# A change to a kernel

A Trainium2 kernel in Tile. Each change is traced through the code before it is run; then its result is given, and at the end why.

## The inputs

From the reference program:

~~~python
D_MODEL = 1024
BATCH = 1
SEQ = 256
DEPTH = 2
MIX_WIDTH = 2 * D_MODEL
HEAD_DIM = 128
HGRN_WIDTH = MIX_WIDTH // 2
NSA_WIDTH = MIX_WIDTH - HGRN_WIDTH
HGRN_HEADS = HGRN_WIDTH // HEAD_DIM
NSA_HEADS = NSA_WIDTH // HEAD_DIM
NSA_KV_GROUPS = 2
NSA_HEADS_PER_GROUP = NSA_HEADS // NSA_KV_GROUPS
KV_WIDTH = NSA_KV_GROUPS * HEAD_DIM
N_BRANCHES = 3
HGRN_CHUNK = 64
CMP_BLOCK = 32
CMP_STRIDE = 16
SEL_BLOCK = 64
N_SELECT = 16
WINDOW = 512
Q_BLOCK = 128
ROPE_THETA = 500000.0
ROT_DIM = HEAD_DIM // 4
NORM_EPS = 1e-6
FORCE_SCORE = 1e4
IN_SPLITS = (HGRN_WIDTH, HGRN_WIDTH, HGRN_WIDTH, HGRN_WIDTH,
             NSA_WIDTH, KV_WIDTH, KV_WIDTH, KV_WIDTH, KV_WIDTH, KV_WIDTH, KV_WIDTH,
             NSA_HEADS * N_BRANCHES, NSA_WIDTH)
IN_COLS = sum(IN_SPLITS)
kernel_name = "hgrn2_nsa_parallel_hybrid"
_drawn_inputs = setup_inputs
def setup_inputs(seed: int = 0) -> dict:
    key = jax.random.key(seed)
    k = jax.random.split(key, 16)
    def nrm(kk, shape, scale):
        return jax.random.normal(kk, shape, jnp.float32) * scale
    L, D = CMP_BLOCK, HEAD_DIM
    return {
        "x": nrm(k[0], (BATCH, SEQ, D_MODEL), 1.0),
        "pre_norm": 1.0 + nrm(k[1], (DEPTH, D_MODEL), 0.02),
        "post_norm": 1.0 + nrm(k[2], (DEPTH, D_MODEL), 0.02),
        "w_in": nrm(k[3], (DEPTH, D_MODEL, IN_COLS), D_MODEL ** -0.5),
        "hgrn_lb_logits": nrm(k[4], (DEPTH, HGRN_WIDTH), 0.5),
        "hgrn_out_norm": 1.0 + nrm(k[5], (DEPTH, HEAD_DIM), 0.02),
        "cmp_pos_k": nrm(k[6], (DEPTH, L, D), 0.1),
        "cmp_w1_k": nrm(k[7], (DEPTH, L * D, D), (L * D) ** -0.5),
        "cmp_b1_k": nrm(k[8], (DEPTH, D), 0.01),
        "cmp_w2_k": nrm(k[9], (DEPTH, D, D), D ** -0.5),
        "cmp_pos_v": nrm(k[10], (DEPTH, L, D), 0.1),
        "cmp_w1_v": nrm(k[11], (DEPTH, L * D, D), (L * D) ** -0.5),
        "cmp_b1_v": nrm(k[12], (DEPTH, D), 0.01),
        "cmp_w2_v": nrm(k[13], (DEPTH, D, D), D ** -0.5),
        "w_out": nrm(k[14], (DEPTH, MIX_WIDTH, D_MODEL), MIX_WIDTH ** -0.5),
    }
def setup_inputs(seed=0):
    import zlib
    import numpy as np
    out = dict(_drawn_inputs(seed))
    spreads = {}
    factors = {'cmp_pos_k': 8.0, 'cmp_b1_k': 64.0, 'cmp_b1_v': 8.0}
    for name, (base, spread) in spreads.items():
        noise = np.random.default_rng([zlib.crc32(name.encode()), seed]).standard_normal(out[name].shape)
        drawn = base * np.exp(spread * noise) if base else spread * noise
        out[name] = __import__('jax').numpy.asarray(drawn.astype(out[name].dtype))
    for name, factor in factors.items():
        out[name] = (out[name] * factor).astype(out[name].dtype)
    return out
~~~

## The kernel

This version passes the check below. Parts that the changes do not touch are left out, as marked.

~~~python
import heapq
import numpy as np
from contextlib import ExitStack
import concourse.bass as bass
import concourse.tile as tile
import concourse.bacc as bacc
from concourse import mybir
from concourse.bass_utils import run_bass_kernel_spmd
F32 = mybir.dt.float32
F32R = mybir.dt.float32r
U8 = mybir.dt.uint8
BF = mybir.dt.bfloat16
AF = mybir.ActivationFunctionType
OP = mybir.AluOpType
AX = mybir.AxisListType
D = 1024
T = 256
DEPTH = 2
HD = 128
NH = 8
G = 2
KT = D // 128
NT = T // 128
NCMP = 15
RH = 16
EPS = 1e-6
NEG = -1e30
C_HQ, C_HF, C_HI, C_HZ, C_NQ = 0, 1024, 2048, 3072, 4096
C_KC, C_KS, C_KW, C_NG, C_NZ = 5120, 5632, 6144, 6656, 6680
SCALE = HD ** -0.5
LEVELS = (1, 2, 4, 8, 16, 32)
CTW = 544
SAFE = 1e-35
UW = 1072
RING = 8
LAG = 6.0
CS = (0.0, 3.0)
CP = (2.0, 3.0)
# ... lines 39 to 41 left out
LQ = 4.0
LK = 8.0
LH = 10.0
PW = 7.0
PS = 48.0
def shape_tables():
    def rope(pos, scale):
        inv = np.float32(500000.0) ** (np.float32(-2.0) * np.arange(RH, dtype=np.float32) / np.float32(32))
        ang = pos.astype(np.float32)[:, None] * inv.astype(np.float32)[None, :]
        c = np.cos(ang.astype(np.float64)).astype(np.float32)
        s = np.sin(ang.astype(np.float64)).astype(np.float32)
        return np.concatenate([c, c, -s, s], axis=1) * np.float32(scale)
    t = np.arange(T)
    j = np.arange(128)
    parts = [np.eye(128, dtype=np.float32)]
    for scale in (SCALE, 1.0):
        r = rope(t, scale)
        parts.append(r[:128])
        parts.append(r[128:])
    e = 16 * np.arange(NCMP) + 31
    rc = np.zeros((128, 64), np.float32)
    rc[:NCMP] = rope(e, 1.0)
    parts.append(rc)
    for a in range(NT):
        cm = np.where(e[None, :] <= (a * 128 + j)[:, None], 0.0, NEG)
        parts.append(np.concatenate([cm, np.full((128, 1), NEG / 10)], axis=1).astype(np.float32))
    sel = np.zeros((128, 2, 30), np.float32)
    for part in range(2):
        for a in range(2):
# ... lines 71 to 73 left out
            sel[34 * part + 32 + a, a, :] = 1.0
    parts.append(sel.reshape(128, 60))
    f = np.concatenate(parts, axis=1).astype(np.float32)
    f = np.ascontiguousarray(np.pad(f, ((0, 0), (0, CTW - f.shape[1]))))
    causal = np.where(j[None, :] <= j[:, None], 0.0, NEG).astype(np.float32)
# ... lines 79 to 81 left out
    for b in LEVELS:
        tt = np.concatenate([np.arange(x + b, x + 2 * b) for x in range(0, 128, 2 * b)])
        ms.append((j[:, None] // (2 * b) == tt[None, :] // (2 * b)) & (j[:, None] % (2 * b) < b))
    m = np.ascontiguousarray(np.concatenate(ms, axis=1).astype(np.float32))
    return f, f2, m
def build(ctx, tc, A, out):
    nc = tc.nc
    V, S, P = nc.vector, nc.scalar, nc.tensor
    cp = ctx.enter_context(tc.tile_pool(name="cp", bufs=1))
    wp = ctx.enter_context(tc.tile_pool(name="wp", bufs=1))
    sp = ctx.enter_context(tc.tile_pool(name="sp", bufs=2))
    pp = ctx.enter_context(tc.tile_pool(name="pp", bufs=1, space=bass.MemoryType.PSUM))
    def bank(tag, bufs):
        return pp.tile([128, 512], F32, name="ps_" + tag, tag=tag, bufs=bufs)
    def mmb():
        return bank("mm", 3)
    def sb_():
        return bank("s", 2)
    def tb():
        return bank("t", 2)
    def ob():
        return bank("o", 1)
    clock, heap, count = [0.0], [], [0]
    def later(lag, fn, ch):
        heapq.heappush(heap, (clock[0] + lag, count[0], ch, fn))
        count[0] += 1
    def tick(us):
        clock[0] += us
        while heap and heap[0][0] <= clock[0]:
            heapq.heappop(heap)[3]()
    def flush(*chs):
        while any(h[2] in chs for h in heap):
            due = min(h for h in heap if h[2] in chs)
            heap.remove(due)
            heapq.heapify(heap)
            due[3]()
    def quad(a, g, dt):
        return wp.tile([128, 4, 128], dt, name="q%d%d" % (a, g), tag="q%d%d" % (a, g), bufs=1)
    def slot(tag, dt=F32):
        return wp.tile([128, 1088 if tag in ("N0", "N1") else 1024], dt, name="s" + tag, tag=tag, bufs=1)
    def small(shape, nm, bufs=2):
        return sp.tile(shape, F32, name=nm, tag=nm, bufs=bufs)
    dp = ctx.enter_context(tc.tile_pool(name="dp", bufs=1, space=bass.MemoryType.DRAM))
    xs = dp.tile([T, D], F32, name="xs")
    def load_x(l, tiles=range(NT), parts=1):
        src = A["x"][0] if l == 0 else xs
        r = []
        n = D // parts
        for a in tiles:
            t = slot("B%d" % (2 + a))[:, :D]
            for q in range(parts):
                nc.sync.dma_start(out=t[:, q * n:(q + 1) * n], in_=src[a * 128:(a + 1) * 128, q * n:(q + 1) * n])
            r.append(t)
        return r
    def load_bc(tag, src, l):
        g = slot(tag)[:, :D]
        nc.sync.dma_start(out=g, in_=src[l:l + 1, :].to_broadcast([128, D]))
        return [g[:, 0:512], g[:, 512:1024]]
    def in_group(l, c0, n):
        w = A["w_in"][l].rearrange("(k p) n -> p k n", p=128)
        return [(w[:, 2 * u:2 * u + 2, c0:c0 + n], (2, n)) for u in range(KT // 2)]
    def in_pairs(l, c0):
        w = A["w_in"][l].rearrange("(k p) n -> p k n", p=128)
        return [(w[:, 4 * u:4 * u + 4, c0 + 256 * h:c0 + 256 * h + 256], (4, 256)) for h in range(2) for u in range(2)]
    def cmp_units(l, nm):
        w = A[nm][l].rearrange("(a r d) o -> d r a o", a=2, r=16)
        return [(w[:, 4 * u:4 * u + 4], (4, 2, 128)) for u in range(4)]
    def out_units(l):
        w = A["w_out"][l].rearrange("(k p) n -> p k n", p=128)
        return [(w[:, k, :], (D,)) for k in range(2 * KT)]
    plan = []
    for l in range(DEPTH):
        plan += in_group(l, C_NQ, 512) + in_group(l, C_NQ + 512, 512)
        plan += in_pairs(l, C_HF) + in_pairs(l, C_HF + 512)
# ... lines 156 to 162 left out
    class Ring:
        def __init__(self):
            self.made, self.taken, self.used = [], 0, 0
            self.split, self.lag = [], 0.0
        def convert(self, n):
            while len(self.split) < n:
                raw, hi, lo, shaped = self.made[len(self.split)]
                S.copy(out=hi, in_=raw)
                V.tensor_tensor(out=lo, in0=raw, in1=hi.bitcast(F32), op=OP.subtract)
                self.split.append((shaped(hi), shaped(lo)))
        def fill(self, n=RING):
            while len(self.made) < min(len(plan), self.used + n):
# ... lines 175 to 177 left out
                raw = wp.tile([128, UW], F32, name="raw", tag="raw", bufs=3)[:, :w]
                hi = wp.tile([128, UW], F32R, name="whi", tag="whi", bufs=RING)[:, :w]
                lo = wp.tile([128, UW], F32R, name="wlo", tag="wlo", bufs=RING)[:, :w]
                def shaped(t, dims=dims):
                    if len(dims) == 3:
                        return t.rearrange("p (a b c) -> p a b c", a=dims[0], b=dims[1])
                    if len(dims) == 2:
                        return t.rearrange("p (a b) -> p a b", a=dims[0])
                    return t
                if len(dims) == 3:
                    for a in range(dims[1]):
                        nc.sync.dma_start(out=shaped(raw)[:, :, a, :], in_=src[:, :, a, :])
                else:
                    nc.sync.dma_start(out=shaped(raw), in_=src)
                self.made.append((raw, hi, lo, shaped))
                if self.lag:
                    later(self.lag, lambda n=len(self.made): self.convert(n), "w")
                else:
                    self.convert(len(self.made))
        def take(self, n):
            self.convert(self.taken + n)
            r = self.split[self.taken:self.taken + n]
            assert len(r) == n
            self.taken += n
            return r
        def done(self, n):
            self.used += n
            self.fill()
    ct = cp.tile([128, CTW], F32, name="ct")
# ... lines 207 to 212 left out
    cm3 = cp.tile([128, 384], BF, name="cm3")
    posh = cp.tile([128, 128], F32R, name="posh")
    posl = cp.tile([128, 128], F32R, name="posl")
    colT = cp.tile([128, 32], F32, name="colT")
    lb = cp.tile([128, 2, NH], F32, name="lb")
    w2 = cp.tile([128, 2, 128], F32, name="w2")
    eps_t = cp.tile([128, 1], F32, name="eps_t")
    eps_w = cp.tile([128, 1], F32, name="eps_w")
    pat = cp.tile([128, 1024], U8, name="pat")
    mask64 = cp.tile([128, 128], U8, name="mask64")
    fl = cp.tile([128, DEPTH * 2], F32, name="fl")
    act3 = cp.tile([128, G, 96], F32, name="act3")
    pcs = cp.tile([128, 4, 96], F32, name="pcs")
    ATt = cp.tile([128, 2048], F32, name="ATt")
    AT = [ATt[:, 1024 * i:1024 * (i + 1)].rearrange("p (x t) -> p x t", x=8) for i in range(2)]
    kTh = cp.tile([128, G, 528], F32R, name="kTh")
    kTl = cp.tile([128, G, 528], F32R, name="kTl")
    def consts():
        nc.sync.dma_start(out=ct, in_=A["ct"])
    def consts2():
        rows = sp.tile([128, 128], F32, name="rows", tag="st", bufs=2)
        prow = sp.tile([128, 128], F32, name="prow", tag="st", bufs=2)
        m2 = sp.tile([128, 256], F32, name="m2", tag="st", bufs=2)
# ... lines 236 to 253 left out
        V.tensor_copy(out=posh, in_=ps[:, 0:128])
        V.tensor_tensor(out=posl, in0=ps[:, 0:128], in1=posh.bitcast(F32), op=OP.subtract)
        V.tensor_copy(out=colT, in_=ps[:, 128:160])
        V.tensor_copy(out=mask64, in_=m2[:, 128:256])
        V.tensor_copy(out=cm3[:, 128:256], in_=m2[:, 0:128])
        lower_bound()
    def lower_bound():
# ... lines 261 to 264 left out
        V.tensor_tensor(out=m, in0=z0, in1=z1, op=OP.max)
        V.tensor_tensor(out=e[:, 0, :], in0=z0, in1=m, op=OP.subtract)
        V.tensor_tensor(out=e[:, 1, :], in0=z1, in1=m, op=OP.subtract)
        S.activation(out=e, in_=e, func=AF.Exp)
        V.tensor_tensor(out=s, in0=e[:, 0, :], in1=e[:, 1, :], op=OP.add)
        V.reciprocal(out=s, in_=s)
        V.tensor_tensor(out=e, in0=e, in1=s[:, None, :].to_broadcast([128, 2, NH]), op=OP.mult)
        V.tensor_tensor(out=s, in0=e[:, 0, :], in1=e[:, 1, :], op=OP.add)
        V.tensor_tensor(out=s, in0=s, in1=e[:, 0, :], op=OP.subtract)
        V.tensor_scalar(out=lb[:, 0, :], in0=s, scalar1=0.0, scalar2=None, op0=OP.max)
        V.tensor_scalar(out=lb[:, 1, :], in0=lb[:, 0, :], scalar1=-1.0, scalar2=1.0, op0=OP.mult, op1=OP.add)
    Hhi = cp.tile([128, NT, KT, 128], F32R, name="Hhi")
    Hlo = cp.tile([128, NT, KT, 128], F32R, name="Hlo")
    N = [None, None]
    qlo = cp.tile([128, NT, NH, 128], F32R, name="qlo")
    Qh, OT = {}, {}
    vhi = cp.tile([128, NT, 2, T], F32R, name="vhi")
    vlo = cp.tile([128, NT, 2, T], F32R, name="vlo")
    vcs = cp.tile([128, G, HD], F32R, name="vcs")
    gt = cp.tile([128, NT, NH, 3], F32, name="gt")
    def rstd_of(ss, n, width, nm):
        r = small([128, width], nm)
        S.activation(out=r, in_=ss, func=AF.Sqrt, bias=eps_t, scale=1.0 / n)
        V.reciprocal(out=r, in_=r)
        return r
    def norm_in(xa, a, gpre, tag, lag):
        h = slot(tag)[:, :D]
        ss = small([128, 2], "ss")
        for q in range(2):
            S.activation(out=h[:, q * 512:(q + 1) * 512], in_=xa[:, q * 512:(q + 1) * 512], func=AF.Square,
                         accum_out=ss[:, q:q + 1])
        V.tensor_tensor(out=ss[:, 0:1], in0=ss[:, 0:1], in1=ss[:, 1:2], op=OP.add)
        r = rstd_of(ss[:, 0:1], D, 1, "r1")
        for q in range(2):
            V.scalar_tensor_tensor(out=h[:, q * 512:(q + 1) * 512], in0=xa[:, q * 512:(q + 1) * 512], scalar=r,
                                   in1=gpre[q], op0=OP.mult, op1=OP.mult)
        def turn_h():
            for q in range(2):
                ps = tb()
                for k in range(4):
                    P.transpose(out=ps[:, k * 128:(k + 1) * 128],
                                in_=h[:, (4 * q + k) * 128:(4 * q + k + 1) * 128], identity=ident)
                hi = Hhi[:, a, 4 * q:4 * q + 4, :].rearrange("p k t -> p (k t)")
                lo = Hlo[:, a, 4 * q:4 * q + 4, :].rearrange("p k t -> p (k t)")
                S.copy(out=hi, in_=ps)
                V.tensor_tensor(out=lo, in0=ps, in1=hi.bitcast(F32), op=OP.subtract)
        if lag:
            later(lag, turn_h, "n")
        else:
            turn_h()
    def mm_a(ps, un, u, a, c, n):
        for i in range(2):
            k = 2 * u + i
            hh, hl = Hhi[:, a, k, :], Hlo[:, a, k, :]
            wh, wl = (t[:, i, c:c + n] for t in un)
            P.matmul(out=ps, lhsT=hh, rhs=wh, start=k == 0, stop=False)
            P.matmul(out=ps, lhsT=hh, rhs=wl, start=False, stop=False)
            P.matmul(out=ps, lhsT=hl, rhs=wh, start=False, stop=k == KT - 1)
        tick(6 * n / 2400.0)
    def mm_b(ps, un, u, c):
        for i in range(4):
            k = 4 * u + i
            hh, hl = Hhi[:, :, k, :], Hlo[:, :, k, :]
            wh, wl = (t[:, i, c:c + 128] for t in un)
            P.matmul(out=ps, lhsT=wh, rhs=hh, start=k == 0, stop=False)
            P.matmul(out=ps, lhsT=wh, rhs=hl, start=False, stop=False)
            P.matmul(out=ps, lhsT=wl, rhs=hh, start=False, stop=k == KT - 1)
            if i % 2:
                tick(6 * 256 / 2400.0)
    def rope(dst, src, tab, n, scale, rows=128):
        t = small([128, n, 32], "rt%d" % n)[:rows]
        S.activation(out=dst[:, :, 32:], in_=src[:, :, 32:], func=AF.Copy, scale=scale)
        c = tab[:rows, None, 0:32].to_broadcast([rows, n, 32])
        s0 = tab[:rows, None, 32:48].to_broadcast([rows, n, 16])
        s1 = tab[:rows, None, 48:64].to_broadcast([rows, n, 16])
        V.tensor_tensor(out=t, in0=src[:, :, 0:32], in1=c, op=OP.mult)
        V.tensor_tensor(out=dst[:, :, 0:16], in0=src[:, :, 16:32], in1=s0, op=OP.mult)
        V.tensor_tensor(out=dst[:, :, 16:32], in0=src[:, :, 0:16], in1=s1, op=OP.mult)
        V.tensor_tensor(out=dst[:, :, 0:32], in0=dst[:, :, 0:32], in1=t, op=OP.add)
    def a_pair(ring, evac, lag):
        units, ps = [], {}
        for n in range(8 + lag):
            for a, i in ((0, n), (1, n - lag)):
                if not 0 <= i < 8:
                    continue
                if a == 0:
# ... lines 351 to 359 left out
    def b_group(ring, evac):
        for hp in range(2):
            un = ring.take(2)
            ps = mmb()
            for i in range(2):
                for u in range(2):
                    mm_b(ps[:, i * 256:(i + 1) * 256], un[u], u, i * 128)
                    if i:
                        ring.done(1)
            evac(hp, ps)
    def nq_evac(a, g, ps):
        st = sp.tile([128, 4, 128], F32, name="st", tag="st", bufs=2)
        rope(st, ps.rearrange("p (h d) -> p h d", h=4), rope_q[a], 4, SCALE)
        def turn_q():
            tp = tb()
            for h in range(4):
                P.transpose(out=tp[:, h * 128:(h + 1) * 128], in_=st[:, h, :], identity=ident)
            Qh[a, g] = quad(a, g, F32R)
            hi = Qh[a, g].rearrange("p h t -> p (h t)")
            lo = qlo[:, a, 4 * g:4 * g + 4, :].rearrange("p h t -> p (h t)")
            S.copy(out=hi, in_=tp)
            V.tensor_tensor(out=lo, in0=tp, in1=hi.bitcast(F32), op=OP.subtract)
        later(LQ, turn_q, "q")
    def nz(ring):
        for g in range(2):
            held = []
            def evac(hp, ps):
                held.append(ps)
                if hp == 0:
                    return
                flush("a%d" % g)
                for i in range(2):
                    z = small([128, 512], "st")
                    S.activation(out=z, in_=held[i], func=AF.Silu)
                    for a in range(NT):
                        ov = OT[a, g][:, 2 * i:2 * i + 2, :]
                        V.tensor_tensor(out=ov, in0=z.rearrange("p (h a t) -> p h a t", h=2, a=2)[:, :, a], in1=ov,
                                        op=OP.mult)
                if g:
                    S.activation(out=eps_w, in_=z[:, 0:1], func=AF.Sqrt, bias=eps_t, scale=0.0)
            b_group(ring, evac)
    def nsplit():
        for a in range(NT):
            for g in range(2):
                zv = OT[a, g]
                hi, lo = Hhi[:, a, 4 * g:4 * g + 4, :], Hlo[:, a, 4 * g:4 * g + 4, :]
                S.copy(out=hi, in_=zv)
                V.tensor_tensor(out=lo, in0=zv, in1=hi.bitcast(F32), op=OP.subtract)
    def kcvc(l, ring):
        kcs = []
        def evac(i, ps):
            KC = slot("N%d" % i, F32R).rearrange("p (r c) -> p r c", c=68)
            src = ps.rearrange("p (g m r) -> p g m r", g=2, r=16)
            hi = KC[:, :, 0:32].rearrange("p r (g m) -> p g m r", g=2)
            lo = KC[:, :, 34:66].rearrange("p r (g m) -> p g m r", g=2)
            for g in range(G):
                S.copy(out=hi[:, g], in_=src[:, g])
                V.tensor_tensor(out=lo[:, g], in0=src[:, g], in1=hi[:, g].bitcast(F32), op=OP.subtract)
            for c0, p_ in ((32, posh), (66, posl)):
                pv = p_[:, (2 * i + l) * 32:(2 * i + l + 1) * 32].rearrange("p (a r) -> p r a", a=2)
                V.tensor_copy(out=KC[:, :, c0:c0 + 2], in_=pv.bitcast(F32))
            kcs.append(KC)
        b_group(ring, evac)
        return kcs
    def compress(l, i, ring, KC):
        un = ring.take(4)
        yp = sb_()
        for r in range(16):
            wh, wl = (t[:, r % 4].rearrange("p a o -> p (a o)") for t in un[r // 4])
            P.matmul(out=yp[0:68, 0:256], lhsT=KC[:, r, :], rhs=wh, start=r == 0, stop=False)
            P.matmul(out=yp[0:68, 0:256], lhsT=KC[:, r, :], rhs=wl, start=False, stop=r == 15)
            if r % 4 == 3:
                ring.done(1)
# ... lines 433 to 435 left out
        S.copy(out=ys[0:68], in_=yp[0:68, 0:256])
        def sums():
            y1 = tb()
            for a in range(2):
                P.matmul(out=y1[:, 0:30], lhsT=ys[0:68, a * 128:(a + 1) * 128], rhs=sel[0:68, a, :],
                         start=a == 0, stop=a == 1)
            S.activation(out=act, in_=y1[:, 0:30], func=AF.Silu, bias=colT[:, 2 * i + l:2 * i + l + 1])
            if i:
                S.activation(out=eps_w, in_=act[:, 0:1], func=AF.Exp, scale=0.0)
                a3 = act3.rearrange("p g (c n) -> p g c n", c=3)
                S.copy(out=a3[:, :, :, 0:NCMP], in_=act.rearrange("p (g n) -> p g n", g=2)[:, :, None, :]
                       .to_broadcast([128, 2, 3, NCMP]))
            later(L2[i], second, "c")
        def second():
            y2 = tb()
            n = 96 if i else NCMP
            for g in range(G):
                lhs = act3[:, g, :] if i else act[:, g * 15:(g + 1) * 15]
                P.matmul(out=y2[0:n, g * 128:(g + 1) * 128], lhsT=lhs, rhs=w2[:, i, :], start=True, stop=True)
            y2v = y2[0:n, 0:256].rearrange("p (g d) -> p g d", g=2)
            if i:
# ... lines 457 to 459 left out
            kst = sp.tile([128, 2, 128], F32, name="kst", tag="st", bufs=2)
            rope(kst[0:NCMP], y2v, rope_c, 2, 1.0, NCMP)
            def third():
                tp = tb()
                for g in range(G):
                    P.transpose(out=tp[:, g * 128:g * 128 + NCMP], in_=kst[0:NCMP, g, :],
                                identity=ident[0:NCMP, 0:NCMP])
                split_k(256, NCMP, tp.rearrange("p (g n) -> p g n", g=4)[:, 0:2, 0:NCMP])
            later(L3, third, "c")
        later(L1[i], sums, "c")
    def split_k(o, n, src):
        S.copy(out=kTh[:, :, o:o + n], in_=src)
        V.tensor_tensor(out=kTl[:, :, o:o + n], in0=src, in1=kTh[:, :, o:o + n].bitcast(F32), op=OP.subtract)
    KOFF = ((128, 0), (272, 400))
    def keys(a, br, ps):
        kst = sp.tile([128, 2, 128], F32, name="kst", tag="st", bufs=2)
        rope(kst, ps.rearrange("p (g d) -> p g d", g=2), rope_k[a], 2, 1.0)
        def turn_k():
            tp = tb()
            for g in range(G):
                P.transpose(out=tp[:, g * 128:(g + 1) * 128], in_=kst[:, g, :], identity=ident)
            o = KOFF[br][a]
            split_k(o, 128, tp[:, 0:256].rearrange("p (g t) -> p g t", g=2))
        later(LK, turn_k, "k")
    def vals(a, br, ps):
        hi, lo = vhi[:, a, br, :], vlo[:, a, br, :]
        S.copy(out=hi, in_=ps)
        V.tensor_tensor(out=lo, in0=ps, in1=hi.bitcast(F32), op=OP.subtract)
    def kv_s(ring):
        un = ring.take(4)
        for a in range(NT):
            ps = mmb()
            for u in range(4):
                mm_a(ps, un[u], u, a, 0, 512)
                if a:
                    ring.done(1)
            keys(a, 0, ps[:, 0:256])
            vals(a, 0, ps[:, 256:512])
    def kv_w(ring):
        un = ring.take(4)
        for a in range(NT):
# ... lines 501 to 509 left out
            vals(a, 1, ps[:, 0:256])
            S.activation(out=gt[:, a].rearrange("p h b -> p (h b)"), in_=ps[:, 256:280], func=AF.Sigmoid)
    def attend(a, g):
        nk = a + 1
# ... lines 514 to 519 left out
        def scores(i):
            if i % per == 0:
                tag = (("N2",), ("N3", "B4"), ("B2",), ("B3", "B4"))[2 * g + a][i // per]
                box["P"] = slot(tag).rearrange("p (i b t) -> p i b t", i=per, b=2)
            Pm.append(box["P"][:, i % per])
            ps = sb_()
            qh, ql = Qh[a, g][:, i, :], qlo[:, a, 4 * g + i, :]
            def qk(out, k0, k1):
                P.matmul(out=out, lhsT=qh, rhs=kTh[:, g, k0:k1], start=True, stop=False)
                P.matmul(out=out, lhsT=qh, rhs=kTl[:, g, k0:k1], start=False, stop=False)
                P.matmul(out=out, lhsT=ql, rhs=kTh[:, g, k0:k1], start=False, stop=True)
            if a == 0:
                qk(ps[:, 0:272], 128, 400)
                sb = [ps[:, 0:128], ps[:, 144:272]]
                mk = [cm3[:, 128:256]] * 2
                cm = ps[:, 128:144]
            else:
                flush("k")
                qk(ps[:, 0:272], 0, 272)
# ... lines 539 to 542 left out
                cm = ps[:, 256:272]
            V.tensor_tensor(out=pc[:, i, :], in0=cm, in1=cmask[a], op=OP.add)
            for b in range(2):
                V.tensor_tensor_reduce(out=sb[b], in0=sb[b], in1=mk[b], scale=-1.0, scalar=3e38, op0=OP.add,
                                       op1=OP.min, accum_out=nm[:, i, b:b + 1])
            for b in range(2):
                S.activation(out=Pm[i][:, b, :], in_=sb[b], func=AF.Exp, bias=nm[:, i, b:b + 1], scale=-1.0,
                             accum_out=sm[:, i, 1 + b:2 + b])
        def cmp_exp():
            m = small([128, 4], "cm")
            V.tensor_reduce(out=m, in_=pc, axis=AX.X, op=OP.max)
            V.tensor_tensor(out=pc, in0=pc, in1=m[:, :, None].to_broadcast([128, 4, 16]), op=OP.subtract)
            S.activation(out=pc, in_=pc, func=AF.Exp)
        def coefs():
            V.tensor_reduce(out=sm[:, :, 0], in_=pc, axis=AX.X, op=OP.add)
            V.tensor_scalar(out=sm, in0=sm, scalar1=1e-30, scalar2=None, op0=OP.max)
            V.reciprocal(out=sm, in_=sm)
            V.tensor_tensor(out=sm, in0=sm, in1=gt[:, a, 4 * g:4 * g + 4, :], op=OP.mult)
            V.tensor_tensor(out=pc, in0=pc, in1=sm[:, :, 0:1].to_broadcast([128, 4, 16]), op=OP.mult)
# ... lines 562 to 569 left out
        def turn_c():
            box["pcT"] = sp.tile([128, 512], F32R, name="pcT", tag="st", bufs=2)
            tp = tb()
            for h in range(4):
                P.transpose(out=tp[0:96, h * 128:(h + 1) * 128], in_=pcs[:, h, :], identity=ident)
            S.copy(out=box["pcT"][0:96], in_=tp[0:96])
        def turn_p(turn, hp, k):
            PT = slot("%s%d" % ("NB"[g], turn % 2), F32R)[:, 0:1024].rearrange("p (x y) -> p x y", x=2)
            kp = nk - 1 - k
            tp = tb()
            for b in range(2):
                c = (kp if b == 0 else k) * 128
                for i in range(2):
                    P.transpose(out=tp[:, (b * 2 + i) * 128:(b * 2 + i + 1) * 128],
                                in_=Pm[2 * hp + i][:, b, c:c + 128], identity=ident)
            S.copy(out=PT[:, 0, :], in_=tp)
            V.tensor_tensor(out=PT[:, 1, :], in0=tp, in1=PT[:, 0, :].bitcast(F32), op=OP.subtract)
            PTs[hp, k] = PT
        def values(hp, k):
# ... lines 589 to 592 left out
            PT = PTs.pop((hp, k))
            if k == 0:
                P.matmul(out=oh, lhsT=vcs[0:96, g, :], rhs=box["pcT"][0:96, hp * 256:(hp + 1) * 256],
                         start=True, stop=False)
            for b in range(2):
                ph, pl = (PT[:, z, b * 256:(b + 1) * 256] for z in range(2))
                vh, vl = (t[:, k, b, g * 128:(g + 1) * 128] for t in (vhi, vlo))
                P.matmul(out=oh, lhsT=vh, rhs=ph, start=False, stop=False)
                P.matmul(out=oh, lhsT=vh, rhs=pl, start=False, stop=False)
                P.matmul(out=oh, lhsT=vl, rhs=ph, start=False, stop=(k == nk - 1 and b == 1))
            if (hp, k) == (1, nk - 1):
                OT[a, g] = quad(a, g, F32)
                S.copy(out=OT[a, g], in_=box["o"].rearrange("p (h t) -> p h t", h=4))
        soft = [lambda i=i: scores(i) for i in range(4)] + [cmp_exp, coefs]
        steps = [(hp, k) for hp in range(2) for k in range(nk)]
        late = [lambda: turn_p(0, *steps[0]), turn_c]
        for n, st in enumerate(steps):
            if n + 1 < len(steps):
                late.append(lambda m=n + 1: turn_p(m, *steps[m]))
            late.append(lambda m=n: values(*steps[m]))
        return soft, late
    def attention(wait, span):
# ... lines 615 to 617 left out
        for a, g in order + [(None, None)]:
            soft, late = attend(a, g) if a is not None else ([], [])
            ch = "a%d" % g if g is not None else None
            n = max(len(soft), len(prev))
            for i in range(n):
                if i < len(soft):
                    seq.append((1.0 if prev else 1.6, ch, soft[i]))
                if i < len(prev):
                    seq.append((1.0,) + prev[i])
            prev = [(ch, f) for f in late]
        step = span / sum(w for w, ch, f in seq)
# ... lines 629 to 631 left out
    HT = (("A0", "A1", "A2", "A3"), ("B0", "B1", "B2", "B3"))
    def hgrn_fk(l, c, ring, F, K, scaled):
        def evac(hp, ps):
            s = slice(hp * 512, hp * 512 + 512)
            S.activation(out=F[:, s], in_=ps, func=AF.Sigmoid)
            S.activation(out=K[:, s], in_=ps, func=AF.Sigmoid, scale=-1.0)
            if l > 0:
                for i in range(2):
                    h = 4 * c + 2 * hp + i
                    s1 = slice(hp * 512 + i * 256, hp * 512 + (i + 1) * 256)
                    S.activation(out=F[:, s1], in_=F[:, s1], func=AF.Identity, scale=lb[:, 1, h:h + 1],
                                 bias=lb[:, 0, h:h + 1])
                    if scaled:
                        V.tensor_scalar(out=K[:, s1], in0=K[:, s1], scalar1=lb[:, 1, h:h + 1], scalar2=None,
                                        op0=OP.mult)
        b_group(ring, evac)
    def hgrn_fast(l, c, ring):
        F, C, K, Q = (slot(t)[:, 0:1024] for t in HT[c])
        hgrn_fk(l, c, ring, F, K, False)
        fs = small([128, 8, 2, 2], "fs")
        ce = small([128, 8, 2, 2], "ce")
# ... lines 653 to 673 left out
        def forward():
            V.tensor_copy(out=fs.rearrange("p u x y -> p (u x y)"), in_=Fb[:, :, 0])
            V.memset(Fb[:, :, 0:1], 0.0)
            V.tensor_tensor_scan(out=C, data0=F, data1=pat, initial=0.0, op0=OP.mult, op1=OP.add)
        def ends():
            V.tensor_copy(out=ce.rearrange("p u x y -> p (u x y)"), in_=Cb[:, :, 31])
# ... lines 680 to 686 left out
            V.tensor_scalar(out=rc, in0=gc, scalar1=SAFE, scalar2=None, op0=OP.max)
            V.reciprocal(out=rc, in_=rc)
            okb = ok[:, :, None].to_broadcast([128, 8, 2])
            V.tensor_tensor(out=km[:, :, :, 1], in0=rc[:, 1], in1=okb, op=OP.mult)
# ... lines 691 to 697 left out
        def backward():
            V.tensor_tensor_scan(out=Q[:, 0:1023][:, ::-1], data0=F[:, 1:1024][:, ::-1],
                                 data1=K1[:, 1:1024][:, ::-1], initial=kf[:, 31:32], op0=OP.mult, op1=OP.add)
        def scale():
            V.tensor_tensor(out=K, in0=K, in1=Q, op=OP.mult)
        def refs():
            V.tensor_copy(out=base[:, :, :, 0], in_=fs[:, :, :, 0])
            V.tensor_tensor(out=base[:, :, :, 1], in0=fs[:, :, :, 0], in1=gc[:, 0], op=OP.mult)
            V.tensor_tensor(out=p64, in0=base[:, :, :, 1], in1=ce[:, :, :, 1], op=OP.mult)
            V.tensor_copy(out=mx[:, :, 0, :], in_=b4[:, :, 1, 0, :])
            V.tensor_tensor(out=mx[:, :, 1, :], in0=b4[:, :, 1, 1, :],
                            in1=p4[:, :, 1, 0:1].to_broadcast([128, 4, 2]), op=OP.mult)
            V.tensor_tensor(out=kx[:, :, 0], in0=c4[:, :, 0, 0, 1], in1=p4[:, :, 0, 1], op=OP.mult)
            V.tensor_copy(out=kx[:, :, 1], in_=c4[:, :, 0, 1, 1])
        def lower_keys():
            K4 = K.rearrange("p (h a x t) -> p h a x t", h=4, a=2, x=2)
            V.tensor_tensor(out=k64.rearrange("p (u t) -> p u t", u=8),
                            in0=K.rearrange("p (u x t) -> p u x t", u=8, x=2)[:, :, 0, :],
                            in1=ce[:, :, 0, 1:2].to_broadcast([128, 8, 64]), op=OP.mult)
            V.tensor_tensor(out=kxt.rearrange("p (h x t) -> p h x t", h=4, x=2), in0=K4[:, :, 0],
                            in1=kx[:, :, :, None].to_broadcast([128, 4, 2, 64]), op=OP.mult)
        for i, f in enumerate((forward, ends, backward, scale, refs, lower_keys)):
            later(CS[c] + CP[c] * i, f, "p%d" % c)
        def rest():
            flush("p%d" % c)
            def q_evac(hp, ps):
                s = slice(hp * 512, hp * 512 + 512)
                V.tensor_tensor(out=Q[:, s], in0=ps, in1=C[:, s], op=OP.mult)
# ... lines 726 to 728 left out
            V.tensor_tensor(out=q64.rearrange("p (u y t) -> p u y t", u=8, y=2),
                            in0=Q.rearrange("p (u x y t) -> p u x y t", u=8, x=2, y=2)[:, :, 1],
                            in1=base[:, :, 1, :, None].to_broadcast([128, 8, 2, 32]), op=OP.mult)
            V.tensor_tensor(out=qx.rearrange("p (h b t) -> p h b t", h=4, b=4),
                            in0=Q5[:, :, 1].rearrange("p h x y t -> p h (x y) t"),
                            in1=mx.rearrange("p h x y -> p h (x y)")[:, :, :, None].to_broadcast([128, 4, 4, 32]),
                            op=OP.mult)
            V.tensor_tensor(out=Qh[:, :, 0, :], in0=Qh[:, :, 0, :], in1=rf[:, :, None].to_broadcast([128, 16, 32]),
                            op=OP.mult)
            def block(hp):
                ps = sb_()
                for i in range(4):
                    b = 4 * hp + i
                    P.matmul(out=ps[:, i * 128:(i + 1) * 128], lhsT=K[:, b * 128:(b + 1) * 128],
                             rhs=Q[:, b * 128:(b + 1) * 128], start=True, stop=True)
                V.copy_predicated(out=AT[c][:, 4 * hp:4 * hp + 4, :],
                                  mask=mask64[:, None, :].to_broadcast([128, 4, 128]),
                                  data=ps.rearrange("p (i t) -> p i t", i=4))
            def level64():
                ps = sb_()
                for b in range(8):
                    P.matmul(out=ps[0:64, b * 64:(b + 1) * 64], lhsT=k64[:, b * 64:(b + 1) * 64],
                             rhs=q64[:, b * 64:(b + 1) * 64], start=True, stop=True)
                S.copy(out=AT[c][0:64, :, 64:128], in_=ps[0:64].rearrange("p (u t) -> p u t", u=8))
            for i, f in enumerate((lambda: block(0), lambda: block(1), level64, lambda: cross(kxt, qx, 128, c))):
                later(LH + 1.5 * i, f, "h%d" % c)
        return rest
    AXs = [None]
    def cross(kt, qt, st, c):
        ps = sb_()
        for i in range(4):
            P.matmul(out=ps[:, i * 128:(i + 1) * 128], lhsT=kt[:, i * st:i * st + 128],
                     rhs=qt[:, i * st:i * st + 128], start=True, stop=True)
        if c == 0:
            AXs[0] = slot("A3")
        S.copy(out=AXs[0][:, c * 512:(c + 1) * 512], in_=ps)
    def hgrn_general(l, c, ring, lm):
        Pf, qd, KS, QP = (slot(t)[:, 0:1024] for t in HT[c])
        hgrn_fk(l, c, ring, Pf, KS, True)
        def rest():
            def q_evac(hp, ps):
                s = slice(hp * 512, hp * 512 + 512)
                S.copy(out=qd[:, s], in_=ps)
                V.tensor_tensor(out=QP[:, s], in0=ps, in1=Pf[:, s], op=OP.mult)
            b_group(ring, q_evac)
            for hp in range(2):
                ps = sb_()
                for i in range(4):
                    b = 4 * hp + i
                    P.matmul(out=ps[:, i * 128:(i + 1) * 128], lhsT=KS[:, b * 128:(b + 1) * 128],
                             rhs=qd[:, b * 128:(b + 1) * 128], start=True, stop=True)
                V.tensor_tensor(out=AT[c][:, 4 * hp:4 * hp + 4, :], in0=ps.rearrange("p (i t) -> p i t", i=4),
                                in1=ident[:, None, :].to_broadcast([128, 4, 128]), op=OP.mult)
            for li, B in enumerate(LEVELS + (64,)):
                ps = sb_()
                nb = 64 // B
                qv = QP.rearrange("p (x two b) -> p x two b", two=2, b=B)
                kv_ = KS.rearrange("p (x two b) -> p x two b", two=2, b=B)
                pv = Pf.rearrange("p (x two b) -> p x two b", two=2, b=B)[:, :, :, 0:1]
                ms = 64 if B == 64 else 128
                for b in range(8):
                    P.matmul(out=ps[0:ms, b * 64:(b + 1) * 64].rearrange("p (x b) -> p x b", b=B),
                             lhsT=KS[:, b * 128:b * 128 + ms], rhs=qv[:, b * nb:(b + 1) * nb, 1, :],
                             start=True, stop=True)
                av = AT[c].rearrange("p x (n two b) -> p x n two b", two=2, b=B)[:, :, :, 1, :]
                pv4 = ps.rearrange("p (x n b) -> p x n b", x=8, b=B)
                if B == 64:
                    V.tensor_copy(out=av[0:64], in_=pv4[0:64])
                else:
                    mk = lm[:, li * 64:(li + 1) * 64].rearrange("p (n b) -> p n b", b=B)
                    V.copy_predicated(out=av, mask=mk[:, None].to_broadcast([128, 8, nb, B]), data=pv4)
                n = 1024 // (2 * B)
                V.tensor_tensor(out=qv[:, :, 1, :], in0=qv[:, :, 1, :], in1=pv[:, :, 0, :].to_broadcast([128, n, B]),
                                op=OP.mult)
                V.tensor_tensor(out=kv_[:, :, 0, :], in0=kv_[:, :, 0, :], in1=pv[:, :, 1, :].to_broadcast([128, n, B]),
                                op=OP.mult)
                if B < 64:
                    V.tensor_tensor(out=pv[:, :, 0, :], in0=pv[:, :, 0, :], in1=pv[:, :, 1, :], op=OP.mult)
            cross(KS, QP[:, 128:], 256, c)
        return rest
    def hgrn_o(l, vi):
        ax = AXs[0].rearrange("p (c i t) -> p c i t", c=2, i=4)
        ss = small([128, NT, 8], "hss")
        sq = slot("A2")
        def mix(a, c):
            o = sb_()
            for i in range(4):
                os_ = o[:, i * 128:(i + 1) * 128]
                h = 4 * c + i
                vs = slice(h * 128, (h + 1) * 128)
                if a:
                    P.matmul(out=os_, lhsT=ax[:, c, i, :], rhs=vi[0][:, vs], start=True, stop=False)
                P.matmul(out=os_, lhsT=AT[c][:, 2 * i + a, :], rhs=vi[a][:, vs], start=a == 0, stop=True)
            ov = AT[c].rearrange("p (i x) t -> p i x t", x=2)[:, :, a, :]
            S.copy(out=ov, in_=o.rearrange("p (i t) -> p i t", i=4))
            for i in range(4):
                S.activation(out=sq[:, i * 128:(i + 1) * 128], in_=ov[:, i, :], func=AF.Square,
                             accum_out=ss[:, a, 4 * c + i:4 * c + i + 1])
        def norm():
            r = small([128, NT, 8], "hr")
            S.activation(out=r, in_=ss, func=AF.Sqrt, bias=eps_t, scale=1.0 / HD)
            V.reciprocal(out=r, in_=r)
            rs[0] = r
        rs = [None]
        for n, (a, c) in enumerate(((0, 0), (0, 1), (1, 0), (1, 1))):
            later(3.0 + 1.5 * n, lambda a=a, c=c: mix(a, c), "o")
        later(9.5, norm, "o")
        return rs
    def hi(ring):
        flush("h0", "h1")
        vi = [slot("A0"), slot("A1")]
        def evac(a, g, ps):
            S.copy(out=vi[a][:, g * 512:(g + 1) * 512], in_=ps)
        a_pair(ring, evac, 3)
        return vi
    def hz(l, ring, rs):
        held = {}
        def evac(a, c, ps):
            held[a, c] = ps
            if c == 0:
                return
            flush("o", "a0")
            N[a] = [slot("N%d" % (2 * a + i), F32R)[:, 0:1024].rearrange("p (k t) -> p k t", k=NH) for i in range(2)]
            zg = slot("A2")
            for c in range(2):
                S.activation(out=zg[:, c * 512:(c + 1) * 512], in_=held[a, c], func=AF.Silu)
            for c in range(2):
                og = sp.tile([128, 4, 128], F32, name="og", tag="st", bufs=2)
                for i in range(4):
                    V.scalar_tensor_tensor(out=og[:, i, :], in0=AT[c][:, 2 * i + a, :],
                                           scalar=rs[0][:, a, 4 * c + i:4 * c + i + 1],
                                           in1=zg[:, (4 * c + i) * 128:(4 * c + i + 1) * 128],
                                           op0=OP.mult, op1=OP.mult)
                later(2.5 + 1.5 * c, lambda c=c, og=og: turn_o(a, c, og), "u")
        def turn_o(a, c, og):
            tp = tb()
            for i in range(4):
                P.transpose(out=tp[:, i * 128:(i + 1) * 128], in_=og[:, i, :], identity=ident)
            hi_, lo_ = (t[:, 4 * c:4 * c + 4, :].rearrange("p k t -> p (k t)") for t in N[a])
            gn = colT[:, 4 + l:5 + l]
            S.activation(out=hi_, in_=tp, func=AF.Copy, scale=gn)
            V.scalar_tensor_tensor(out=lo_, in0=tp, scalar=gn, in1=hi_.bitcast(F32), op0=OP.mult, op1=OP.subtract)
        a_pair(ring, evac, 8)
    def mm_o(ps, hi, lo, un, c, first, last):
        c0, n = c
        wh, wl = (t[:, c0:c0 + n] for t in un)
        P.matmul(out=ps, lhsT=hi, rhs=wh, start=first, stop=False)
        P.matmul(out=ps, lhsT=hi, rhs=wl, start=False, stop=False)
        P.matmul(out=ps, lhsT=lo, rhs=wh, start=False, stop=last)
        tick(3 * n / 2400.0)
    HALF = ((0, 512), (512, 512))
    LAST = ((0, 512), (512, 256), (768, 256))
    def finish(l, a, y, xa, gpost, gpre, parts):
        last = l == DEPTH - 1
        yn = slot("A%d" % (2 * a))[:, :D]
        sq = small([128, 512], "st")
        ss = small([128, 3], "yss")
        n = len(parts)
        for i, (c0, w) in enumerate(parts):
            S.activation(out=sq[:, 0:w], in_=y[i], func=AF.Square, accum_out=ss[:, i:i + 1])
            if i == 1:
                V.tensor_tensor(out=ss[:, 0:1], in0=ss[:, 0:1], in1=ss[:, 1:2], op=OP.add)
            V.tensor_tensor(out=yn[:, c0:c0 + w], in0=y[i], in1=gpost[:, c0:c0 + w], op=OP.mult)
        if n == 3:
            V.tensor_tensor(out=ss[:, 0:1], in0=ss[:, 0:1], in1=ss[:, 2:3], op=OP.add)
        r = rstd_of(ss[:, 0:1], D, 1, "r1")
        for c0, w in parts:
            s = slice(c0, c0 + w)
            V.scalar_tensor_tensor(out=xa[:, s], in0=yn[:, s], scalar=r, in1=xa[:, s], op0=OP.mult, op1=OP.add)
            dst = out[0] if last else xs
            nc.sync.dma_start(out=dst[a * 128:(a + 1) * 128, s], in_=xa[:, s])
        if not last:
            norm_in(xa, a, gpre, "A%d" % (2 * a + 1), 8.0 if a == 0 else 0)
    def out_proj(l, ring):
        xr = load_x(l)
        gpost = slot("B1")[:, :D]
        nc.sync.dma_start(out=gpost, in_=A["post_norm"][l:l + 1, :].to_broadcast([128, D]))
        gpre = load_bc("B0", A["pre_norm"], l + 1) if l + 1 < DEPTH else None
        y = [[mmb(), mmb()], [mmb(), ob()]]
        parts = [HALF, HALF]
        if l == DEPTH - 1:
            parts[1] = LAST
            tail = sb_()
            y[1] = [y[1][0], y[1][1][:, 0:256], tail[:, 0:256]]
        for k in range(8):
            un = ring.take(1)[0]
            for a in range(NT):
                for c, p in enumerate(parts[a]):
                    mm_o(y[a][c], N[a][0][:, k, :], N[a][1][:, k, :], un, p, k == 0, False)
            ring.done(1)
        un = ring.take(8)
        for a in range(NT):
            if a == 0 or l == DEPTH - 1:
                order = [(k, c) for c in range(len(parts[a])) for k in range(8)]
            else:
                order = [(k, c) for k in range(8) for c in range(2)]
            for k, c in order:
                mm_o(y[a][c], Hhi[:, a, k, :], Hlo[:, a, k, :], un[k], parts[a][c], False, k == 7)
                if a == 1 and c == len(parts[a]) - 1:
                    ring.done(1)
            finish(l, a, y[a], xr[a], gpost, gpre, parts[a])
    def layers(general):
        ring = Ring()
        lm = None
        if not general:
            V.memset(eps_t, EPS)
            S.activation(out=eps_w, in_=eps_t, func=AF.Sqrt)
        grow = slot("B0")[0:1, :D]
        ones = slot("B4")[0:1, 0:128]
        V.memset(ones, 1.0)
        nc.sync.dma_start(out=grow, in_=A["pre_norm"][0:1, :])
        xr = load_x(0, (0,), 2)
        gpre = [mmb(), mmb()]
        for q in range(2):
            P.matmul(out=gpre[q], lhsT=ones, rhs=grow[:, q * 512:(q + 1) * 512], start=True, stop=True)
        if general:
            lf = slot("B1")[:, 0:384]
            lm = pat[:, 0:384]
            nc.sync.dma_start(out=lf, in_=A["lm"])
            V.tensor_copy(out=lm, in_=lf)
        else:
            consts()
        ring.fill(2)
        norm_in(xr[0], 0, gpre, "A1", 0)
        xr += load_x(0, (1,), 1)
        ring.fill(4)
        norm_in(xr[1], 1, gpre, "A3", 0)
        ring.fill()
        ring.lag = LAG
        if not general:
            consts2()
        for l in range(DEPTH):
            a_pair(ring, nq_evac, 8 if l else 4)
            rests = []
            for c in range(2):
                if general:
                    rests.append(hgrn_general(l, c, ring, lm))
                else:
                    if l and c == 0:
                        nc.gpsimd.memset(ATt, 0.0)
                    rests.append(hgrn_fast(l, c, ring))
            for i, nm in enumerate(("cmp_w2_k", "cmp_w2_v")):
                nc.sync.dma_start(out=w2[:, i, :], in_=A[nm][l])
            kcs = kcvc(l, ring)
            kv_w(ring)
            compress(l, 0, ring, kcs[0])
            kv_s(ring)
            compress(l, 1, ring, kcs[1])
            flush("q")
            attention(PW, PS)
            for c in range(2):
                rests[c]()
            vi = hi(ring)
            rs = hgrn_o(l, vi)
            hz(l, ring, rs)
            nz(ring)
            flush("a0", "a1", "o", "u")
            if l == DEPTH - 1 and not general:
                decide()
            nsplit()
            out_proj(l, ring)
            flush("n")
    fi = cp.tile([1, 1], mybir.dt.int32, name="fi")
    def decide():
        fm = small([128, 1], "fm", 1)
        f1 = small([1, 1], "f1", 1)
        V.tensor_reduce(out=fm, in_=fl, axis=AX.X, op=OP.min)
        ps = tb()
        P.transpose(out=ps[0:1, 0:128], in_=fm, identity=ident)
        V.tensor_reduce(out=f1, in_=ps[0:1, 0:128], axis=AX.X, op=OP.min)
        V.tensor_scalar(out=fi, in0=f1, scalar1=SAFE, scalar2=None, op0=OP.is_lt)
    layers(False)
    v = nc.values_load(fi[0:1, 0:1], min_val=0, max_val=1,
                       skip_runtime_bounds_check_because="a comparison gives 0 or 1")
    with tc.If(v > 0, preferred_fallthrough_block=False):
        layers(True)
_INS = ["x", "pre_norm", "post_norm", "w_in", "hgrn_lb_logits", "hgrn_out_norm", "cmp_pos_k", "cmp_w1_k", "cmp_b1_k",
        "cmp_w2_k", "cmp_pos_v", "cmp_w1_v", "cmp_b1_v", "cmp_w2_v", "w_out"]
def kernel(**inputs):
    nc = bacc.Bacc("TRN2", target_bir_lowering=False, num_devices=1)
    arrays = {n: np.ascontiguousarray(inputs[n]) for n in _INS}
    arrays["ct"], arrays["ct2"], arrays["lm"] = shape_tables()
    A = {n: nc.dram_tensor("in_" + n, a.shape, mybir.dt.from_np(a.dtype), kind="ExternalInput").ap()
         for n, a in arrays.items()}
    out = nc.dram_tensor("out_x", (1, T, D), F32, kind="ExternalOutput").ap()
    with tile.TileContext(nc) as tc, ExitStack() as ctx:
        build(ctx, tc, A, out)
    r = run_bass_kernel_spmd(nc, [{"in_" + n: a for n, a in arrays.items()}], core_ids=[0])
    return r.results[0]["out_x"]
~~~

## The check

Each version is built for the chip and then run in the instruction-level simulator with its race detector on. The run must end, and the outputs must be finite and agree with the reference within bounds. A version can fail by a data race, a semaphore race, a deadlock, NaN or inf, wrong values, a read of memory that it has not written, or a refusal by the build. The simulator fills memory that was never written with NaN and refuses most reads of bytes that still belong to an earlier tile. Tile gives a tile its slot at its first write; tiles of one tag take their slots in the order in which the code first writes them, while other ready work may be reordered; a deadlock over slots is found when the kernel is built.

## Change 1, to the kernel above

~~~diff
--- before.py
+++ after.py
@@ -886,12 +886,13 @@
         n = len(parts)
         for i, (c0, w) in enumerate(parts):
             S.activation(out=sq[:, 0:w], in_=y[i], func=AF.Square, accum_out=ss[:, i:i + 1])
-            if i == 1:
-                V.tensor_tensor(out=ss[:, 0:1], in0=ss[:, 0:1], in1=ss[:, 1:2], op=OP.add)
+            if i:
+                V.tensor_tensor(out=ss[:, 0:1], in0=ss[:, 0:1], in1=ss[:, i:i + 1], op=OP.add)
+            if i == n - 1:
+                r = small([128, 1], "r1")
+                S.activation(out=r, in_=ss[:, 0:1], func=AF.Sqrt, bias=eps_t, scale=1.0 / D)
             V.tensor_tensor(out=yn[:, c0:c0 + w], in0=y[i], in1=gpost[:, c0:c0 + w], op=OP.mult)
-        if n == 3:
-            V.tensor_tensor(out=ss[:, 0:1], in0=ss[:, 0:1], in1=ss[:, 2:3], op=OP.add)
-        r = rstd_of(ss[:, 0:1], D, 1, "r1")
+        V.reciprocal(out=r, in_=r)
         for c0, w in parts:
             s = slice(c0, c0 + w)
             V.scalar_tensor_tensor(out=xa[:, s], in0=yn[:, s], scalar=r, in1=xa[:, s], op0=OP.mult, op1=OP.add)
@@ -926,6 +927,8 @@
                 mm_o(y[a][c], Hhi[:, a, k, :], Hlo[:, a, k, :], un[k], parts[a][c], False, k == 7)
                 if a == 1 and c == len(parts[a]) - 1:
                     ring.done(1)
+            if a == 1 and l == DEPTH - 1:
+                return lambda: finish(l, a, y[a], xr[a], gpost, gpre, parts[a])
             finish(l, a, y[a], xr[a], gpost, gpre, parts[a])
     def layers(general):
         ring = Ring()
@@ -986,8 +989,9 @@
             if l == DEPTH - 1 and not general:
                 decide()
             nsplit()
-            out_proj(l, ring)
+            last = out_proj(l, ring)
             flush("n")
+        return last
     fi = cp.tile([1, 1], mybir.dt.int32, name="fi")
     def decide():
         fm = small([128, 1], "fm", 1)
@@ -997,11 +1001,13 @@
         P.transpose(out=ps[0:1, 0:128], in_=fm, identity=ident)
         V.tensor_reduce(out=f1, in_=ps[0:1, 0:128], axis=AX.X, op=OP.min)
         V.tensor_scalar(out=fi, in0=f1, scalar1=SAFE, scalar2=None, op0=OP.is_lt)
-    layers(False)
+    last = layers(False)
     v = nc.values_load(fi[0:1, 0:1], min_val=0, max_val=1,
                        skip_runtime_bounds_check_because="a comparison gives 0 or 1")
-    with tc.If(v > 0, preferred_fallthrough_block=False):
-        layers(True)
+    with tc.If(v > 0, preferred_fallthrough_block=True) as cond:
+        layers(True)()
+    with cond.Else():
+        last()
 _INS = ["x", "pre_norm", "post_norm", "w_in", "hgrn_lb_logits", "hgrn_out_norm", "cmp_pos_k", "cmp_w1_k", "cmp_b1_k",
         "cmp_w2_k", "cmp_pos_v", "cmp_w1_v", "cmp_b1_v", "cmp_w2_v", "w_out"]
 def kernel(**inputs):
~~~

### Trace

1. The hunks.
- Hunk 1, `finish`: the adds into `ss[:, 0:1]` (tag "yss") become one add per part with `i > 0`. The Sqrt into `r` (tag "r1", bufs 2) moves inside the loop at `i == n - 1`. `V.reciprocal` follows the loop.
- Hunk 2, `out_proj`: for `a == 1`, `l == 1` it returns a closure over `finish` instead of calling it. This touches `y[1]` (PSUM tags mm, o, s), `xr[1]` (B3), `gpost` (B1), `yn` (A2), "st", "yss", "r1" and `out` rows 128:256.
- Hunk 3, `layers`: keeps and returns the result of `out_proj`.
- Hunk 4: the If gets `preferred_fallthrough_block=True`. The If branch runs `layers(True)()`, and a new Else branch runs `last()` from the fast pass.

2. Hunk 1, two parts (`HALF`, n = 2).
- i = 0: Square with `accum_out=ss[:, 0:1]`, no add, no Sqrt, then `yn[:, 0:512]`.
- i = 1: the accumulator goes to `ss[:, 1:2]`, the add gives ss0 + ss1, Sqrt writes `r`, then `yn[:, 512:1024]`.
- Is column 2 of `ss`, never written here, read? The add reads `ss[:, i:i + 1]` with i at most 1, so no.

3. Hunk 1, three parts (`LAST`, n = 3, widths 512, 256, 256).
- i = 1 adds ss1 and i = 2 adds ss2. Sqrt at i = 2 is traced after that add.
- The total covers 1024 columns, which matches `scale=1.0 / D`.
- `r` is written by ScalarE Sqrt, then read and rewritten by `V.reciprocal(out=r, in_=r)`, then read as the pointer scalar. These are the operations `rstd_of` performed, with `bias=eps_t`, shape [128, 1] and the same tag.
- On ScalarE the Sqrt follows the last Square in both versions. On VectorE the last `yn` multiply now sits between the add and the reciprocal, and it touches neither `ss` nor `r`.
- Square and the multiply both read PSUM `y[i]` from different engines. Tile serialises a same-bank pair of two engines within a tensor, so this closes.

4. Hunks 2 and 3, return values.
- For l = 0 `out_proj` finishes both tiles and returns None.
- For l = 1, a = 0 finishes in place. For a = 1 all matmuls and the eight `ring.done(1)` calls (c == 2, k = 0..7) are traced before the `return`.
- The lambda binds `l = 1` and `a = 1`. The function returns at once, so `a` is not rebound.
- `layers` returns that closure, so `layers(True)()` calls a function and not None.
- `finish` with `last` true does not call `norm_in`, queues nothing through `later`, and ignores `gpre = None`.

5. If branch, values.
- `layers(True)` reloads `x`, recomputes both layers, and its own closure writes rows 128:256. Rows 0:128 are rewritten after the fast pass wrote them.
- In the Else branch `last()` writes rows 128:256 from the fast tiles. Each path writes all 256 rows of `out`.

6. Hunk 4, tile lifetimes. The fast-pass tiles that `last()` reads are written before the If and last read in the Else branch:
- `y[1][0]`, the third `mmb()` of `y = [[mmb(), mmb()], [mmb(), ob()]]`, tag mm, bufs 3;
- `y[1][1]`, from `ob()`, tag o, `bank("o", 1)`;
- `tail = sb_()`, tag s, bufs 2;
- `xr[1] = slot("B3")`, with `bufs=1`;
- `gpost = slot("B1")`, with `bufs=1`.

Tile releases a tile after all its accessors. In the old code every accessor stood before the If, so these slots were free when `layers(True)` began. Now the last accessor of each is traced after the whole If body.

7. Does the If body need those slots? Run its opening in order.
- `grow` takes B0, `ones` takes B4, and `load_x(0, (0,), 2)` takes B2. None is held by the closure. B2 held `xr[0]`, whose `finish` ran before the If.
- `gpre = [mmb(), mmb()]` takes two mm slots. One of three is held by `y[1][0]`, so two are free and both fit.
- `if general: lf = slot("B1")[:, 0:384]` and `nc.sync.dma_start(out=lf, in_=A["lm"])` come next. This first write needs the only B1 slot, which `gpost` holds until `V.tensor_tensor(out=yn..., in1=gpost[...])` in the Else branch.
- `load_x(0, (1,), 1)` then needs B3, held by `xr[1]` until the final store from `xa`.
- The o tag has one slot. `out_proj` inside `layers(True)` writes a new `ob()` tile while the fast `y[1][1]` is still unread.

8. Can the wait be met?
- An If block is scheduled as a discrete unit, and its instructions cannot be interleaved with those outside it.
- The readers of `gpost` stand in `cond.Else()`, traced after the If body, so they cannot be placed ahead of the `lf` DMA.
- The `lf` write waits for B1's release, that release depends on Else instructions, and those are not scheduled while the If body is incomplete.
- `lm`, copied from `lf`, feeds `copy_predicated` in `hgrn_general`, so the body cannot finish without it. The same holds for B3 through `norm_in(xr[1], ...)`.
- This is a cycle over slots, and such a deadlock is found at build.

9. The one way out, tested.
- At run time the branches are exclusive. On the If path the fast `gpost`, `xr[1]` and `y[1]` are dead, and on the Else path nothing overwrites them.
- A builder that released per branch would accept the kernel and give right values.
- The stated release rule depends on all accessors of a tile and makes no exception for branches.
- No printed line copies these five tiles into storage of their own or raises `bufs`. Under the stated rule step 8 stands.

10. Remaining places.
- Tiles first written inside Else are `yn` (A2), `sq` ("st"), `ss` and `r`. Each is written before its first read within `finish`.
- `fi` is written in `decide()` before `nsplit` and `out_proj`, and `values_load` still reads it after the fast pass.
- The flipped fallthrough flag leaves the condition `v > 0` unchanged.
- No tag is added. PSUM stays at 3 + 2 + 2 + 1 = 8 banks.
- The uses of mm, s and o in `a_pair`, `scores` and `values` are partly left out and are not relied on.

11. Weighing.
- Hunks 1 to 3 close in steps 2 to 5.
- The fault is in hunk 4: single-slot tags B1, B3 and o stay held across an If body that must allocate them. B1 at `lf = slot("B1")` comes first in trace order.
- This does not depend on timing or on the value of `v`, and it precedes any simulation.
- Ranked below it: a refusal reported as a builder check on tiles crossing branches, a read of bytes assigned to a later tile in the Else branch, and a pass if releases are per branch.
- The forecast is a slot deadlock found at build.

Verdict before the run: it deadlocks (chance of passing: 36 in 100).

### Result

The version deadlocked.

~~~text
DeadlockException: Deadlock detected!
Tile sB1_6143 (needed by I-6144, InstDMACopy from kernel.py::950) is waiting for a slot of tag 'B1' of pool 'wp' (bufs=1); all of that tag's slots are held by sB1_5808.
Tile sB3_6182 (needed by I-6183, InstDMACopy from kernel.py::133) is waiting for a slot of tag 'B3' of pool 'wp' (bufs=1); all of that tag's slots are held by sB3_5806.
Tile ps_mm_6244 (needed by I-6245, InstMatmult from kernel.py::320) is waiting for a slot of tag 'mm' of pool 'pp' (bufs=3); all of that tag's slots are held by ps_mm_5812, ps_mm_6139, ps_mm_6140.
Tile whi_6291 (needed by I-6340, InstTensorCopy from kernel.py::170) is waiting for a slot of tag 'whi' (without tag= or offset=, a tile's tag is its name) of pool 'wp' (bufs=8); all of that tag's slots are held by whi_6147, whi_6153, whi_6185, whi_6191, whi_6221, whi_6227, whi_6233, whi_6239.
Tile raw_6355 (needed by I-6358, InstDMACopy from kernel.py::191) is waiting for a slot of tag 'raw' (without tag= or offset=, a tile's tag is its name) of pool 'wp' (bufs=3); all of that tag's slots are held by raw_6290, raw_6314, raw_6330.
If the tiles on a line above must be live at the same time, raise bufs= for their tag or give some of them another tag.
  line 1020, in kernel: with tile.TileContext(nc) as tc, ExitStack() as ctx:
~~~

## Trying a fix

Steps 6 to 8 found this. The message confirms B1 at `lf` (sB1_6143 behind sB1_5808) and B3 at `load_x` (sB3_6182 behind sB3_5806). The third mm holder, ps_mm_5812, is `y[1][0]`. The closure must be traced first, so the blocks change places.

~~~diff
--- before.py
+++ after.py
@@ -1005,8 +1005,8 @@
     v = nc.values_load(fi[0:1, 0:1], min_val=0, max_val=1,
                        skip_runtime_bounds_check_because="a comparison gives 0 or 1")
-    with tc.If(v > 0, preferred_fallthrough_block=True) as cond:
+    with tc.If(v < 1, preferred_fallthrough_block=True) as cond:
+        last()
+    with cond.Else():
         layers(True)()
-    with cond.Else():
-        last()
 _INS = ["x", "pre_norm", "post_norm", "w_in", "hgrn_lb_logits", "hgrn_out_norm", "cmp_pos_k", "cmp_w1_k", "cmp_b1_k",
         "cmp_w2_k", "cmp_pos_v", "cmp_w1_v", "cmp_b1_v", "cmp_w2_v", "w_out"]
~~~

`fi` is 0 or 1, so `v < 1` selects `last()` exactly when `v > 0` would not select the general pass. The last readers of B1, B3 and the fast PSUM tiles now precede the general pass, which can take their slots. PSUM stays at 8 banks and no tile is added. The remaining risk is slots released in one branch and reused in the other: waits there must hold when the first block is skipped. That seems smaller than the fault removed. Chance of passing: 88 in 100.

The patched version deadlocked.

~~~text
DeadlockException: Deadlock detected!
Tile sB1_6163 (needed by I-6164, InstDMACopy from kernel.py::950) is waiting for a slot of tag 'B1' of pool 'wp' (bufs=1); all of that tag's slots are held by sB1_5808.
Tile sB3_6202 (needed by I-6203, InstDMACopy from kernel.py::133) is waiting for a slot of tag 'B3' of pool 'wp' (bufs=1); all of that tag's slots are held by sB3_5806.
Tile ps_mm_6264 (needed by I-6265, InstMatmult from kernel.py::320) is waiting for a slot of tag 'mm' of pool 'pp' (bufs=3); all of that tag's slots are held by ps_mm_5812, ps_mm_6159, ps_mm_6160.
Tile whi_6311 (needed by I-6360, InstTensorCopy from kernel.py::170) is waiting for a slot of tag 'whi' (without tag= or offset=, a tile's tag is its name) of pool 'wp' (bufs=8); all of that tag's slots are held by whi_6167, whi_6173, whi_6205, whi_6211, whi_6241, whi_6247, whi_6253, whi_6259.
[cut]
~~~

### A second try, on top of the first

The first try had the right fault, but its patch fell short. `last()` is now traced before the general pass, yet the same fast tiles sB1_5808, sB3_5806 and ps_mm_5812 still hold their slots when sB1_6163, sB3_6202 and ps_mm_6264 need them. The list of waits is cut after whi_6311. The tiles are created outside the pair, and the pair with its `cond.Else()` likely counts as one unit, so that no slot held on entry comes free between the two blocks, whichever order they have. Line `with cond.Else():` of the change thus sets the cycle off. A repair can end the conditional block of `last()` before the general pass opens its own. Two separate `tc.If` blocks with opposite conditions do so and keep the postponed `finish`; more buffers for B1, B3 and mm would cost SBUF and a ninth PSUM bank.

~~~diff
--- before.py
+++ after.py
@@ -1005,7 +1005,7 @@
     v = nc.values_load(fi[0:1, 0:1], min_val=0, max_val=1,
                        skip_runtime_bounds_check_because="a comparison gives 0 or 1")
-    with tc.If(v < 1, preferred_fallthrough_block=True) as cond:
+    with tc.If(v < 1, preferred_fallthrough_block=True):
         last()
-    with cond.Else():
+    with tc.If(v > 0, preferred_fallthrough_block=False):
         layers(True)()
 _INS = ["x", "pre_norm", "post_norm", "w_in", "hgrn_lb_logits", "hgrn_out_norm", "cmp_pos_k", "cmp_w1_k", "cmp_b1_k",
~~~

The releases of B1, B3 and `y[1]` can now stand between the two blocks, as those of the fast pass stood before the single If in the passing kernel. The conditions exclude each other, so rows 128:256 are written by one path alone. PSUM stays at 8 banks. The new risk is that releases after the first If are not made before the second is scheduled, or that waits miscount over a skipped block; both look less likely than a pass. Chance of passing: 80 in 100.

The patched version passed the check.

The run confirms that two separate blocks let the build finish and the outputs agree; it was not run on a chip. The patch cures the fault for the check and keeps the postponed `finish`. It gives up the Else pairing and so tests `v` twice. The first try's "which can take their slots" was false: the first patched run still deadlocked. The second try's "thus sets the cycle off" is not limited to the first patch: in change 1 too the readers stood in a block of the same pair as the general pass. Why slots stay held through the pair remains inferred. The skipped general pass is not shown to have been simulated.

## Why change 1 failed

The rule that decides the case is read from the three runs: a tile written before a `tc.If` and read in either of its two blocks keeps its slot while both blocks are scheduled. No allowance is made for exclusive branches. Trace order alone does not free it: with `last()` in the first block and `layers(True)()` in `cond.Else()`, the same holders stayed. With the general pass in an If of its own the build passed. So step 8's account, that the readers stand after the If body, is true of change 1 but too narrow as a rule.

The `whi` and `raw` lines of the first message likely follow from the missing B3 tile and mm bank, since the weights in those slots wait for matmuls that cannot be placed.

The same allocations stand in the passing kernel, protected because every `finish` of the fast pass is traced before the If.

On a chip. The build stops while the instructions are being ordered, so no program exists and nothing reaches a chip.

The trace in hindsight. Steps 6 to 8 decided it: B1 and B3 stay held while the general pass asks for them.

Step 9's doubt is settled: for a tile written before the `tc.If`, releases are not per branch. The first try showed more, that tracing the readers first does not free the slots inside one If and Else. Step 7 counted two free mm slots for `gpre` correctly but stopped before the next mm request, which the message reports; step 10 set that aside because `a_pair` is partly left out. The hold on tag o (steps 7, 11) does not appear in the printed lines, likely because scheduling stalls earlier (not run alone). In the patched version the block of `last()`, which reads `y[1][1]`, ends before the general pass opens. That version also passes with hunks 1 to 3 in place, though none was run alone.

To carry over. When work is moved from before a `tc.If` into one of its blocks, list every earlier pool tile that the work reads, and count those tiles as held through both the If and its `Else()`, whichever block reads them. Compare each tag's `bufs` with what the other block allocates, starting with the `bufs=1` tags. Where the reading block comes first, a separate `tc.If` for the other block lets the slots go in between.
